# A change to a kernel

A Trainium2 kernel in Tile. Each change is traced through the code before it is run; then its result is given, and at the end why.

## The reference

~~~python
import math
import jax, jax.numpy as jnp
from jax import lax
import numpy as np
D_MODEL = 1024
BATCH = 1
SEQ = 512
DEPTH = 2
FOX_HEADS = 8
FOX_HEAD_DIM = 64
DIFF_HEADS = 4
DIFF_HEAD_DIM = 64
DIFF_V_DIM = 2 * DIFF_HEAD_DIM
FOX_WIDTH = FOX_HEADS * FOX_HEAD_DIM
DIFF_WIDTH = DIFF_HEADS * DIFF_V_DIM
MIX_WIDTH = FOX_WIDTH + DIFF_WIDTH
D_FF = 2816
Q_BLOCK = 128
ROPE_THETA = 10000.0
NORM_EPS = 1e-5
FFN_RES_WEIGHT = 0.5
IN_SPLITS = [FOX_WIDTH, FOX_WIDTH, FOX_WIDTH, FOX_HEADS,
             2 * DIFF_HEADS * DIFF_HEAD_DIM, 2 * DIFF_HEADS * DIFF_HEAD_DIM, DIFF_WIDTH]
IN_COLS = int(sum(IN_SPLITS))
IN_OFFSETS = [int(v) for v in np.cumsum(IN_SPLITS)[:-1]]
kernel_name = "hymba_fox_diffattn_macaron"
def _rmsnorm(x, gain):
    x32 = x.astype(jnp.float32)
    y = x32 * lax.rsqrt(jnp.mean(x32 * x32, axis=-1, keepdims=True) + NORM_EPS)
    return (y * gain.astype(jnp.float32)).astype(x.dtype)
def _swiglu(h, w_gate_up, w_down):
    g, u = jnp.split(h @ w_gate_up, 2, axis=-1)
    return (jax.nn.silu(g) * u) @ w_down
def _rope_tables(seq, dim):
    inv_freq = 1.0 / (ROPE_THETA ** (jnp.arange(0, dim, 2, dtype=jnp.float32) / dim))
    pos = jnp.arange(seq, dtype=jnp.float32)
    freqs = pos[:, None] * inv_freq[None, :]
    emb = jnp.concatenate([freqs, freqs], axis=-1)
    return jnp.cos(emb), jnp.sin(emb)
def _apply_rope(t, cos, sin):
    t32 = t.astype(jnp.float32)
    t1, t2 = jnp.split(t32, 2, axis=-1)
    rot = jnp.concatenate([-t2, t1], axis=-1)
    return (t32 * cos + rot * sin).astype(t.dtype)
def _causal_block_attention(q_f, k_f, v_f, cum_f, q_d, k_d, v_d, lam):
    B, Hf, S, Df = q_f.shape
    Hd, Dh = q_d.shape[1], q_d.shape[-1]
    Dv = v_d.shape[-1]
    nb = S // Q_BLOCK
    qf_blk = jnp.moveaxis(q_f.reshape(B, Hf, nb, Q_BLOCK, Df), 2, 0)
    cf_blk = jnp.moveaxis(cum_f.reshape(B, Hf, nb, Q_BLOCK), 2, 0)
    qd_blk = jnp.moveaxis(q_d.reshape(B, Hd, 2, nb, Q_BLOCK, Dh), 3, 0)
    k_pos = jnp.arange(S)
    scale_f = Df ** -0.5
    scale_d = Dh ** -0.5
    def one_block(args):
        qf, cf, qd, blk = args
        q_pos = blk * Q_BLOCK + jnp.arange(Q_BLOCK)
        causal = k_pos[None, :] <= q_pos[:, None]
        s_f = jnp.einsum('bhqd,bhkd->bhqk', qf, k_f).astype(jnp.float32) * scale_f
        s_f = s_f + cf[..., :, None] - cum_f[..., None, :]
        s_f = jnp.where(causal, s_f, -jnp.inf)
        p_f = jax.nn.softmax(s_f, axis=-1)
        o_f = jnp.einsum('bhqk,bhkd->bhqd', p_f.astype(v_f.dtype), v_f)
        s_d = jnp.einsum('bhcqd,bhckd->bhcqk', qd, k_d).astype(jnp.float32) * scale_d
        s_d = jnp.where(causal, s_d, -jnp.inf)
        p_d = jax.nn.softmax(s_d, axis=-1)
        a_d = p_d[:, :, 0] - lam * p_d[:, :, 1]
        o_d = jnp.einsum('bhqk,bhkd->bhqd', a_d.astype(v_d.dtype), v_d)
        return o_f, o_d
    o_f, o_d = lax.map(one_block, (qf_blk, cf_blk, qd_blk, jnp.arange(nb)))
    o_f = jnp.moveaxis(o_f, 0, 2).reshape(B, Hf, S, Df)
    o_d = jnp.moveaxis(o_d, 0, 2).reshape(B, Hd, S, Dv)
    return o_f, o_d
def _hybrid_mixer(h, w_in, forget_bias, lq1, lk1, lq2, lk2, subln, w_out, lambda_init):
    B, S, _ = h.shape
    proj = h @ w_in
    fq, fk, fv, ff, dq, dk, dv = jnp.split(proj, IN_OFFSETS, axis=-1)
    to_heads_f = lambda t: t.reshape(B, S, FOX_HEADS, FOX_HEAD_DIM).transpose(0, 2, 1, 3)
    q_f, k_f, v_f = to_heads_f(fq), to_heads_f(fk), to_heads_f(fv)
    log_f = jax.nn.log_sigmoid((ff + forget_bias).astype(jnp.float32))
    cum_f = jnp.cumsum(log_f.transpose(0, 2, 1), axis=-1)
    to_heads_d = lambda t: t.reshape(B, S, DIFF_HEADS, 2, DIFF_HEAD_DIM).transpose(0, 2, 3, 1, 4)
    cos, sin = _rope_tables(S, DIFF_HEAD_DIM)
    q_d = _apply_rope(to_heads_d(dq), cos, sin)
    k_d = _apply_rope(to_heads_d(dk), cos, sin)
    v_d = dv.reshape(B, S, DIFF_HEADS, DIFF_V_DIM).transpose(0, 2, 1, 3)
    lam = (jnp.exp(jnp.sum(lq1.astype(jnp.float32) * lk1.astype(jnp.float32)))
           - jnp.exp(jnp.sum(lq2.astype(jnp.float32) * lk2.astype(jnp.float32)))
           + lambda_init)
    o_f, o_d = _causal_block_attention(q_f, k_f, v_f, cum_f, q_d, k_d, v_d, lam)
    o_d = _rmsnorm(o_d, subln) * (1.0 - lambda_init)
    o_f = o_f.transpose(0, 2, 1, 3).reshape(B, S, FOX_WIDTH)
    o_d = o_d.transpose(0, 2, 1, 3).reshape(B, S, DIFF_WIDTH)
    return jnp.concatenate([o_f, o_d], axis=-1) @ w_out
def setup_inputs(seed: int = 0) -> dict:
    key = jax.random.key(seed)
    ks = jax.random.split(key, 20)
    nrm = lambda k, shape, fan_in: jax.random.normal(k, shape, jnp.float32) * fan_in ** -0.5
    gain = lambda k, shape: 1.0 + 0.02 * jax.random.normal(k, shape, jnp.float32)
    return {
        "x": jax.random.normal(ks[0], (BATCH, SEQ, D_MODEL), jnp.float32),
        "ffn1_norm": gain(ks[1], (DEPTH, D_MODEL)),
        "ffn1_w_gate_up": nrm(ks[2], (DEPTH, D_MODEL, 2 * D_FF), D_MODEL),
        "ffn1_w_down": nrm(ks[3], (DEPTH, D_FF, D_MODEL), D_FF),
        "mix_norm": gain(ks[4], (DEPTH, D_MODEL)),
        "w_in": nrm(ks[5], (DEPTH, D_MODEL, IN_COLS), D_MODEL),
        "forget_bias": jax.random.uniform(ks[6], (DEPTH, FOX_HEADS), jnp.float32, 1.0, 4.0),
        "lambda_q1": 0.1 * jax.random.normal(ks[7], (DEPTH, DIFF_HEAD_DIM), jnp.float32),
        "lambda_k1": 0.1 * jax.random.normal(ks[8], (DEPTH, DIFF_HEAD_DIM), jnp.float32),
        "lambda_q2": 0.1 * jax.random.normal(ks[9], (DEPTH, DIFF_HEAD_DIM), jnp.float32),
        "lambda_k2": 0.1 * jax.random.normal(ks[10], (DEPTH, DIFF_HEAD_DIM), jnp.float32),
        "diff_subln": gain(ks[11], (DEPTH, DIFF_V_DIM)),
        "w_out": nrm(ks[12], (DEPTH, MIX_WIDTH, D_MODEL), MIX_WIDTH),
        "ffn2_norm": gain(ks[13], (DEPTH, D_MODEL)),
        "ffn2_w_gate_up": nrm(ks[14], (DEPTH, D_MODEL, 2 * D_FF), D_MODEL),
        "ffn2_w_down": nrm(ks[15], (DEPTH, D_FF, D_MODEL), D_FF),
        "final_norm": gain(ks[16], (D_MODEL,)),
    }
def reference(x, ffn1_norm, ffn1_w_gate_up, ffn1_w_down, mix_norm, w_in, forget_bias,
              lambda_q1, lambda_k1, lambda_q2, lambda_k2, diff_subln, w_out,
              ffn2_norm, ffn2_w_gate_up, ffn2_w_down, final_norm):
    for layer in range(DEPTH):
        lambda_init = 0.8 - 0.6 * math.exp(-0.3 * layer)
        x = x + FFN_RES_WEIGHT * _swiglu(_rmsnorm(x, ffn1_norm[layer]),
                                         ffn1_w_gate_up[layer], ffn1_w_down[layer])
        x = x + _hybrid_mixer(_rmsnorm(x, mix_norm[layer]), w_in[layer], forget_bias[layer],
                              lambda_q1[layer], lambda_k1[layer], lambda_q2[layer],
                              lambda_k2[layer], diff_subln[layer], w_out[layer], lambda_init)
        x = x + FFN_RES_WEIGHT * _swiglu(_rmsnorm(x, ffn2_norm[layer]),
                                         ffn2_w_gate_up[layer], ffn2_w_down[layer])
    return _rmsnorm(x, final_norm)
_drawn_inputs = setup_inputs
def setup_inputs(seed=0):
    import zlib
    import numpy as np
    out = dict(_drawn_inputs(seed))
    spreads = {}
    factors = {'ffn1_norm': 4.097,
     'lambda_q2': 4.713,
     'diff_subln': 16.326,
     'ffn2_norm': 5.817,
     'final_norm': 8.139,
     'mix_norm': 2.762}
    for name, (base, spread) in spreads.items():
        noise = np.random.default_rng([zlib.crc32(name.encode()), seed]).standard_normal(out[name].shape)
        drawn = base * np.exp(spread * noise) if base else spread * noise
        out[name] = __import__('jax').numpy.asarray(drawn.astype(out[name].dtype))
    for name, factor in factors.items():
        out[name] = (out[name] * factor).astype(out[name].dtype)
    return out
~~~

## The kernel

This version passes the check below. Parts that the changes do not touch are left out, as marked.

~~~python
import math
from contextlib import ExitStack
import concourse.bass as bass
import concourse.tile as tile
from concourse import mybir
from concourse._compat import with_exitstack
F32 = mybir.dt.float32
F32R = mybir.dt.float32r
BF16 = mybir.dt.bfloat16
AF = mybir.ActivationFunctionType
ALU = mybir.AluOpType
AX = mybir.AxisListType
P = 128
S = 512
D = 1024
KT = D // P
KP = KT // 2
FF = 2816
DEPTH = 2
FOX_H = 8
DIFF_H = 4
NB = S // P
EPS = 1e-5
WARM = 10
V_BANKS = "aaab"
LAG = 1
LEAD = 70
TARGET = [128, 228, 280, 334, 380, 466, 478, 512, 520, 552, 564, 594, 612]
PARTS_OF = [(256, 512, 512, 512, 512, 512)] + [(512, 512, 256, 512, 512, 512)] * (2 * DEPTH - 1)
BLOCKS = ("11", "12", "21", "22")
B11, B21, B22, T1, T2, T3, T4 = range(7)
XFORM = {"1": B11, "2": B21, "3": B22, "4": T4, "5": T1, "6": T2, "7": T3}
STEADY = "1562734"
FIRST = "1256374"
def rf(t):
    return t.bitcast(F32)
@with_exitstack
def trunk(ctx, tc, xT, x, gains, gain_row, w_gu, w_dn, w_in, w_ff, w_out, fbias, lams, subln, consts, rope, out):
    nc = tc.nc
    act, dve, pool, pe, sp = nc.scalar, nc.vector, nc.gpsimd, nc.tensor, nc.sync
    const = ctx.enter_context(tc.tile_pool(name="const", bufs=1))
    sb = ctx.enter_context(tc.tile_pool(name="sb", bufs=1))
    sm = ctx.enter_context(tc.tile_pool(name="sm", bufs=4))
    ps = ctx.enter_context(tc.tile_pool(name="ps", bufs=1, space=bass.MemoryType.PSUM))
    dram = ctx.enter_context(tc.tile_pool(name="dram", bufs=2, space=bass.MemoryType.DRAM))
    turn = {}
    def nxt(key, n):
        i = turn.get(key, 0)
        turn[key] = i + 1
        return i % n
    def psum(tag, name=None):
        return ps.tile([P, S], F32, tag=tag, name=name or f"ps_{tag}", bufs=3 if tag == "a" else 5)
    def home(tag, shape, dt, name):
        return sb.tile(shape, dt, tag=tag, name=name, bufs=1)
    def t_tile(shape, dt, name, i=None):
        return home(f"t{nxt('t', 6) if i is None else i}", shape, dt, name)
    step = [1024]
    def split(src, hi, lo):
        act.copy(out=hi, in_=src)
        dve.tensor_tensor(out=lo, in0=src, in1=rf(hi), op=ALU.subtract)
        return hi, lo
    def split_w(src, hi, lo):
        w = min(step[0], src.shape[-1])
        for o in range(0, src.shape[-1], w):
            split(src[:, o:o + w], hi[:, o:o + w], lo[:, o:o + w])
        return hi, lo
    def ring_tile(tag, cols):
        g = home(tag, [P, 2, 1024], F32R, "wg")
        return g[:, 0, :cols], g[:, 1, :cols]
    def raw_tile(tag, cols, src):
        t = home(tag, [P, 1024], F32, "raw")
        w = min(step[0], cols)
        for o in range(0, cols, w):
            sp.dma_start(out=t[:, o:o + w], in_=src[:, o:o + w])
        return t[:, :cols]
    RING = ("G4", "G3", "G2", "G0", "G1")
    MIX = ("G1", "G2", "G0")
    stream = []
    busy = set()
    def forms(order, groups, cols, where, ring0):
# ... lines 81 to 85 left out
        last = {"11": ("2", "6"), "12": ("3",), "22": ("4",), "5": ("5", "6"), "7": ("7",)}
        def get(b, h, must=True):
            if (b, h) in raw:
                return raw[b, h]
# ... lines 90 to 123 left out
    def gu_units(n, c, order, i):
        groups = PARTS_OF[n][c] // 256
        base = sum(8 if w == 512 else 4 for w in PARTS_OF[n][:c])
        tags = {("11", 0): "R0", ("11", 1): "R1", ("7", 0): "R2", ("22", 0): "V0", ("7", 1): "V1",
                ("22", 1): "V2", ("12", 0): "V3", ("12", 1): "V4", ("5", 0): "s0", ("5", 1): "s1"}
        if groups == 1:
            tags = {(b, 0): tags[b, 1] for b in ("11", "7", "22", "12", "5")}
        return forms(order, groups, 1024, lambda b, h: (
            tags.get((b, h)), w_gu[n, base + BLOCKS.index(b) * groups + h] if b in BLOCKS else None), i)
    def dn_units(n, c, order, i):
        cols = PARTS_OF[n][c] // 256 * 512
        base = sum(PARTS_OF[n][:c]) // 256 * 4 * 512
        tags = {"11": "s2", "7": "R2", "22": "V0", "12": "V3", "5": "s0"}
        def where(b, h):
            src = None
            if b in BLOCKS:
                o = base + BLOCKS.index(b) * cols
                src = w_dn[n, o * P:(o + cols) * P].rearrange("(p s) -> p s", p=P)
            return tags.get(b), src
        return forms(order, 1, cols, where, i)
    def plain(src, raw_tag, tag):
        got = []
        def need():
            if not got and raw_tag not in busy:
                busy.add(raw_tag)
                got.append(raw_tile(raw_tag, 1024, src))
        def make():
            need()
            busy.discard(raw_tag)
            if tag is None:
                w = xt_[len_x.pop(0)]
                return split(got[0], w[:, 0:1024], w[:, 1024:2048])
            return split(got[0], *ring_tile(tag, 1024))
        return tag, 3, need, make
    NCH = len(PARTS_OF[0])
    PARTS = [("u", 0)]
# ... lines 160 to 162 left out
    def part_order(kind, c):
        return FIRST if (kind, c) == ("u", 0) else STEADY
    xt_ = [None] * KP
    len_x = list(range(KP)) * DEPTH
    OUT_K = (4, 5, 6, 7, 0, 1, 2)
# ... lines 168 to 182 left out
    def ensure(n):
        while len(ready) < n and pos[0] < len(stream):
            tag, _, _, make = stream[pos[0]]
            if tag in live:
                return
            pos[0] += 1
            if tag is not None:
                live.add(tag)
            ready.append((tag, make()))
            for i, (_, early, need, _) in enumerate(stream[pos[0]:pos[0] + 9]):
                if i < early and running:
                    need()
    def next_w(ahead=4, keep=False):
        live.discard(now[0])
        ensure(1 + ahead)
        tag, w = ready.pop(0)
        now[0] = None if keep else tag
        return w
    gains_sb = const.tile([P, 7, KT], F32, name="gains_sb")
    ngains = const.tile([P, 7, KT], F32, name="ngains")
    warm_in = const.tile([P, 5], BF16, name="warm_in")
    pool.memset(warm_in, 0.0)
    zero = const.tile([P, 1], F32, name="zero")
# ... lines 206 to 211 left out
    ident = const.tile([P, P], F32, name="ident")
    identb = const.tile([P, P], BF16, name="identb")
    maskw = const.tile([P, S], BF16, name="maskw")
    maskb = maskw[:, S - P:S]
    ones = const.tile([P, P], F32R, name="ones")
    eps_t = const.tile([P, 1], F32, name="eps_t")
    subln_sb = const.tile([P, DEPTH], F32, name="subln_sb")
    fb_sb = const.tile([P, DEPTH, NB, FOX_H], F32, name="fb_sb")
    pt3 = [const.tile([P, 256], F32R, name=f"pt3_{j}") for j in range(2)]
    xs = [const.tile([P, D], F32, name=f"x{t}") for t in range(NB)]
# ... lines 222 to 234 left out
    def refine(y, v, t):
        dve.tensor_tensor(out=t, in0=v, in1=y, op=ALU.mult)
        dve.tensor_tensor(out=t, in0=t, in1=y, op=ALU.mult)
        dve.tensor_scalar(out=t, in0=t, scalar1=-0.5, scalar2=1.5, op0=ALU.mult, op1=ALU.add)
        dve.tensor_tensor(out=y, in0=y, in1=t, op=ALU.mult)
    norm = {}
    def squares(half):
        if "ss" not in norm:
            norm["ss"] = sm.tile([P, NB], F32, tag="ss", name="ss", bufs=2)
        for t in (2 * half, 2 * half + 1):
            sq = home("s2", [P, 1024], F32, "sq")
            act.activation(out=sq, in_=xs[t], func=AF.Square, accum_out=norm["ss"][:, t:t + 1])
    def half_squares(ts, c):
        if "s2" not in norm:
            norm["s2"] = sm.tile([P, 2, NB], F32, tag="ss", name="ss2", bufs=2)
        for t in ts:
            sq = home("s2", [P, S], F32, "sq")
            act.activation(out=sq, in_=xs[t][:, c * S:(c + 1) * S], func=AF.Square,
                           accum_out=norm["s2"][:, c, t:t + 1])
    def rms(ss=None):
        st = sm.tile([P, 4, NB], F32, tag="nst", name="nst", bufs=2)
# ... lines 256 to 265 left out
        norm["rc"], norm["nr"] = rc, nr
    def turn_x(half, kp, tag=None):
        p = psum(tag or "ab"[nxt("turn", 2)], "ps_t")
        for e in range(2):
            for j in range(2):
                k = 2 * kp + e
                pe.transpose(p[:, e * 256 + j * P:e * 256 + (j + 1) * P],
                             xs[2 * half + j][:, k * P:(k + 1) * P], ident)
        return p.rearrange("p (e s) -> p e s", e=2)
    opened = set()
    def prep_plain(n, half, kp, src=None):
        src = turn_x(half, kp) if src is None else src
        if kp not in opened:
            opened.add(kp)
            xt_[kp] = home(f"XA{kp}", [P, 4 * S], F32R, f"XA{kp}")
        for e in range(2):
            g = gains_sb[:, n, 2 * kp + e:2 * kp + e + 1]
            o = e * S + half * 256
            hi, lo = xt_[kp][:, o:o + 256], xt_[kp][:, 2 * S + o:2 * S + o + 256]
            act.activation(out=hi, in_=src[:, e], func=AF.Copy, scale=g)
            dve.scalar_tensor_tensor(out=lo, in0=src[:, e], scalar=g, in1=rf(hi), op0=ALU.mult, op1=ALU.subtract)
    bt = {}
    def form_tiles(i, name):
        return home(f"XA{i}", [P, 2, 4, 256], F32R, name), home(f"XB{i}", [P, 2, 3, 256], F32R, name)
    def form(xf, f, ts):
        t, i = (xf[0], f) if f < 4 else (xf[1], f - 4)
        return t[:, 0, i, ts], t[:, 1, i, ts]
    def form_split(t, ws, i0, i1):
        split(ws, t[:, 0, i0:i1], t[:, 1, i0:i1])
    def prep_forms(n, half, kp, src=None):
        src = turn_x(half, kp) if src is None else src
        g = [gains_sb[:, n, 2 * kp + e:2 * kp + e + 1] for e in range(2)]
        ng = ngains[:, n, 2 * kp:2 * kp + 1]
        if half == 0:
            b = bt[kp] = t_tile([P, 2, 256], F32, "bt", kp)
            for e in range(2):
                act.activation(out=b[:, e], in_=src[:, e], func=AF.Copy, scale=g[e])
            xt_[kp] = form_tiles(kp, f"xf{kp}")
            form_split(xt_[kp][0], b, 0, 2)
            return
        b = bt.pop(kp)
        w = home(f"w{kp % 2}", [P, 5, 256], F32, "ws")
        act.activation(out=w[:, 0], in_=src[:, 1], func=AF.Copy, scale=g[1])
        dve.scalar_tensor_tensor(out=w[:, 1], in0=src[:, 0], scalar=ng, in1=b[:, 0], op0=ALU.mult, op1=ALU.add)
        dve.scalar_tensor_tensor(out=w[:, 3], in0=src[:, 0], scalar=ng, in1=w[:, 0], op0=ALU.mult, op1=ALU.add)
        rest(w, b[:, 1])
        form_split(xt_[kp][0], w[:, 0:2], 2, 4)
        form_split(xt_[kp][1], w[:, 2:5], 0, 3)
    def rest(w, b21):
        dve.scalar_tensor_tensor(out=w[:, 2], in0=w[:, 1], scalar=-1.0, in1=w[:, 0], op0=ALU.mult, op1=ALU.subtract)
        dve.scalar_tensor_tensor(out=w[:, 4], in0=w[:, 2], scalar=-1.0, in1=b21, op0=ALU.mult, op1=ALU.subtract)
    def mm3(p, lhs, rhs, start, stop, again=False):
        (lh, ll), (rh, rl) = lhs, rhs
        pe.matmul(p, lh, rh, start=start, stop=False, skip_group_check=again)
        pe.matmul(p, lh, rl, start=False, stop=False, skip_group_check=again)
        pe.matmul(p, ll, rh, start=False, stop=stop, skip_group_check=again)
# ... lines 322 to 335 left out
    def banks(tag, name):
        return [psum(tag, name) for p in range(2)]
# ... lines 338 to 345 left out
        def keep(nm, p, src):
            t = tl[nm][p] = t_tile([P, S], F32, nm, spots[nm][p])
            act.copy(out=t[:, 0:cols], in_=src[:, 0:cols])
# ... lines 349 to 352 left out
            def w(nm):
                return tl[nm][p][:, cs]
# ... lines 355 to 393 left out
        for kp in range(cols // 256):
# ... lines 395 to 422 left out
    def down(order, after, yf, x_done):
        pa, own = banks("b", "ps_c"), {}
        kps = len(yf)
        def upd(t, half, src, scale):
            xc = xs[t][:, half * S:(half + 1) * S]
            dve.scalar_tensor_tensor(out=xc, in0=src, scalar=scale, in1=xc, op0=ALU.mult, op1=ALU.add)
# ... lines 429 to 444 left out
        for i, q in enumerate(order):
# ... lines 446 to 451 left out
            product(q, 0, kps, S, yf, pp, done)
            for f in after.pop(i, ()):
                f()
            x_done(q)
    def ffn(n, pieces, x_done, first=None):
        hs, yf = {}, {}
        def turned(c):
            yf[c] = []
            fs = turn_h(PARTS_OF[n][c], hs.pop(c), (("X", 2), ("X", 3)) if c == NCH - 1 else ("y0", "y1"), yf[c])
            return {1 + i: [f] for i, f in enumerate(fs)}
        for kind, c in PARTS:
            if (kind, c) == ("u", 0) and first:
                hs[c] = first()
            elif kind == "u":
                after = pieces if c == 0 else turned(c - 1)
                if c == 1 and first:
                    after = {2: after.pop(1), **pieces}
                hs[c] = gate_up(PARTS_OF[n][c], c, part_order(kind, c), after)
            else:
                after = turned(NCH - 1) if c == NCH - 2 else {}
                down(STEADY, after, yf.pop(c), x_done if c == NCH - 1 else lambda q: None)
    side = {}
    LENT = ("s0", "s1", "s2", "V0", "V1", "V2", "V3", "V4")
    def mixer_loads(l):
        rt = home("V4", [P, 2, S], F32, "rope")
        lt = t_tile([P, 7, 64], F32, "lt")
        tri_f = home("V1", [P, S], F32, "tri_f")
        side.update(rope=rt, lt=lt, tri_f=tri_f)
        with tc.issue_after(norm["mark"].ins):
            act.dma_start(out=rt, in_=rope)
            act.dma_start(out=lt[:, 0:4], in_=lams[l:l + 1].partition_broadcast(P))
            act.dma_start(out=lt[:, 6], in_=w_ff[l])
            act.dma_start(out=tri_f, in_=consts[:, 2 * P:2 * P + S])
    def mixer(l, n_next, mid):
        lam_init = 0.8 - 0.6 * math.exp(-0.3 * l)
        busy.update(LENT)
        xg = []
        for k in range(KT):
            xk, o = xt_[k // 2], (k % 2) * S
            xg.append((xk[:, o:o + S], xk[:, 2 * S + o:3 * S + o]))
        rope_t = [side["rope"][:, i] for i in range(2)]
        lt, tri_f = side["lt"], side["tri_f"]
        wf = lt[:, 6].rearrange("p (k h) -> p k h", h=FOX_H)
        tri = home("V2", [P, S], F32R, "tri")
        pg = [home(f"G{3 + i}", [P, 2048], F32, f"pg{i}") for i in range(2)]
        PR = {3: 0, 2: 512, 1: 896, 0: 1152}
        def pr_tile(u, qb):
            w = (qb + 1) * P
            return pg[u % 2][:, PR[qb]:PR[qb] + w]
        def pm_tile():
            return pg[nxt("pm", 2)][:, 1280:1792]
        def pair():
            t = home(f"s{nxt('pair', 3)}", [P, 2, S], F32R, "pair")
            return t[:, 0], t[:, 1]
        ys = [home(f"y{i}", [P, 8, S], F32R, f"y{i}") for i in range(2)]
        bb = [home(f"b{i}", [P, S], F32, f"bb{i}") for i in range(2)]
        def y_pair(i):
            return ys[i // 4][:, i % 4], ys[i // 4][:, 4 + i % 4]
# ... lines 510 to 512 left out
        ls = sm.tile([P, 2], F32, tag="ls", name="ls", bufs=1)
        dve.tensor_reduce(out=ls, in_=lp, axis=AX.X, op=ALU.add)
        nlam = sm.tile([P, 1], F32, tag="nlam", name="nlam", bufs=1)
        sub_s = sm.tile([P, 1], F32, tag="sub_s", name="sub_s", bufs=1)
        dve.tensor_scalar(out=sub_s, in0=subln_sb[:, l:l + 1], scalar1=1.0 - lam_init, scalar2=None, op0=ALU.mult)
        HH = 2 * FOX_H
        wfs = sm.tile([P, KT, HH], F32R, tag="wfs", name="wfs", bufs=1)
# ... lines 520 to 523 left out
        def finish_norm():
            p = psum("b")
            pe.matmul(p, rf(ones), nrm.pop("dg"), start=True, stop=True)
            rb = nrm["rb"] = bb[0]
            act.copy(out=rb, in_=p)
            for i in range(2):
                dve.tensor_tensor(out=rope_t[i], in0=rope_t[i], in1=rb, op=ALU.mult)
            exl = sm.tile([P, 2], F32, tag="exl", name="exl", bufs=1)
            with tc.issue_after(norm["root"].ins):
                act.activation(out=exl, in_=ls, func=AF.Exp)
            dve.tensor_scalar(out=nlam, in0=exl[:, 1:2], scalar1=exl[:, 0:1], scalar2=-lam_init,
                              op0=ALU.subtract, op1=ALU.add)
        def diag():
            dg = t_tile([P, S], F32, "dg")
            for b in range(NB):
                db, r = dg[:, b * P:(b + 1) * P], norm["rc"][:, b:b + 1]
                if b < 2:
                    dve.tensor_scalar(out=db, in0=ident, scalar1=r, scalar2=None, op0=ALU.mult)
                else:
                    act.mul(out=db, in_=ident, mul=r)
            return dg
        def v_mm():
            pv = [psum(c) for c in V_BANKS]
            for b in range(4):
                wh, wl = next_w(2)
                for kk in range(2):
                    k = 2 * b + kk
                    sl = slice(kk * S, (kk + 1) * S)
                    xh, xl = xg[k]
                    for t in range(NB):
# ... lines 554 to 560 left out
        def diff_v():
            rc = norm["rc"]
            yield from v_mm()
            pv = nrm.pop("pv")
            for t in range(NB):
                vh, vl = y_pair(t)
                act.activation(out=vh, in_=pv[t], func=AF.Copy, scale=rc[:, t:t + 1])
                dve.scalar_tensor_tensor(out=vl, in0=pv[t], scalar=rc[:, t:t + 1], in1=rf(vh),
                                         op0=ALU.mult, op1=ALU.subtract)
                vd.append((vh, vl))
# ... lines 571 to 583 left out
        cum_d = dram.tile([FOX_H, S], F32, name="cum_d")
        def gates():
# ... lines 586 to 594 left out
            NZ = NB * FOX_H
# ... lines 596 to 620 left out
            for t in range(NB):
                for j in range(2):
                    pe.matmul(pc[0:FOX_H, t * P:S], sh[:, j, t, :], tri[:, 0:S - t * P],
                              start=t == 0 and j == 0, stop=t == NB - 1 and j == 1)
            cs = t_tile([P, S], F32, "cs")
            act.copy(out=cs[0:FOX_H], in_=pc[0:FOX_H])
# ... lines 627 to 629 left out
        SCALE = -0.125
        def split_q(t):
            qkt = [home(f"XB{nxt('qk', KP)}", [P, 3, S], F32R, "qk") for _ in range(2)]
            q1 = [t[:, 2] for t in qkt]
            for m in range(2):
                own = slice(64 * m, 64 * m + 64)
                oth = slice(64 - 64 * m, P - 64 * m)
                act.mul(out=q1[m][own], in_=t[own], mul=SCALE)
                dve.scalar_tensor_tensor(out=q1[m][oth], in0=t[own], scalar=SCALE, in1=rf(q1[m][own]),
                                         op0=ALU.mult, op1=ALU.subtract)
            return q1, qkt
        def split_k(t, qkt):
            kk = []
            for m in range(2):
                k_ = qkt[m][:, 0:2]
                dup = t_tile([P, S], F32, "kdup")
                for half in range(2):
                    sp.dma_start(out=dup[64 * half:64 * half + 64], in_=t[64 * m:64 * m + 64])
                act.copy(out=k_[:, 0], in_=dup)
                dve.tensor_tensor(out=k_[:, 1], in0=dup, in1=rf(k_[:, 0]), op=ALU.subtract)
                kk.append(k_)
            return kk
        def evict(name, c, p, res):
# ... lines 653 to 656 left out
                dve.tensor_tensor(out=b_, in0=p, in1=rope_t[1], op=ALU.mult)
                dve.tensor_tensor(out=t, in0=p, in1=rope_t[0], op=ALU.mult)
                for q in range(4):
                    o = (q ^ 1) * 32
                    sp.dma_start(out=c_[q * 32:(q + 1) * 32], in_=b_[o:o + 32])
                dve.tensor_tensor(out=t, in0=t, in1=c_, op=ALU.add)
            else:
                dve.tensor_tensor(out=t, in0=p, in1=nrm["rb"], op=ALU.mult)
            if c == 0:
                res.extend(split_q(t))
            else:
                res[1] = split_k(t, res[1])
        wait = []
        def first_proj(name, turn, prep):
            res = []
            ensure(3)
            tag = ready[0][0]
            ws, ps_ = [next_w(2, keep=True), next_w(1)], [psum("a") for _ in range(2)]
            def mms(c, ks):
                for k in ks:
                    sl = slice(k * P, (k + 1) * P)
                    mm3(ps_[c], (ws[c][0][:, sl], ws[c][1][:, sl]), xg[k], k == 0, k == KT - 1)
            mms(0, range(4))
            mms(1, range(2))
            turn()
            mms(1, range(2, 4))
            prep()
            mms(0, range(4, KT))
            live.discard(tag)
            nrm["dg"] = diag()
            mms(1, range(4, KT))
            wait.extend((name, c, ps_[c], res) for c in range(2))
            qk[name] = res
        def proj(name):
            res = []
            for c in range(2):
                wh, wl = next_w(2 if name != ("f", 3) else 1 - c)
                p = psum("a")
                for k in range(KT):
                    sl = slice(k * P, (k + 1) * P)
                    mm3(p, (wh[:, sl], wl[:, sl]), xg[k], k == 0, k == KT - 1)
                    if wait and k == 1:
                        finish_norm()
                        while wait:
                            evict(*wait.pop(0))
                    yield 3
                evict(name, c, p, res)
            qk[name] = res
        units = [("d", h) for h in range(DIFF_H)] + [("f", h) for h in range(FOX_H)]
        probs = [[] for _ in units]
        def scores(q1, kk, m, qb, masked):
            n = (qb + 1) * P
            w = max(n, 256)
            p = psum("b")
            lq = q1[m][:, qb * P:n]
            pe.matmul(p[:, 0:w], lq, kk[m][:, 0, 0:w], start=True, stop=False)
            pe.matmul(p[:, 0:w], lq, kk[m][:, 1, 0:w], start=False, stop=not masked)
            if masked:
                pe.matmul(p[:, qb * P:n], identb, maskb, start=False, stop=True)
            return p
        cbs = {}
        def softmax_step(u, qb):
            kind, h = units[u]
            n = (qb + 1) * P
            st = sm.tile([P, 6], F32, tag="st", name="st", bufs=6)
            if kind == "d":
                q1, kk = qk[("d", h)]
                pm = []
                for m in range(2):
                    p = scores(q1, kk, m, qb, False)
                    e = pr_tile(u, qb) if m == 0 else pm_tile()
                    dve.tensor_tensor_reduce(out=e[:, 0:n], in0=p[:, 0:n], in1=maskw[:, S - n:S], op0=ALU.add,
# ... lines 729 to 738 left out
            else:
                q1, kk = qk[("f", h // 2)]
                if qb == 0:
                    cbs[h] = rope_t[h % 2]
                    sp.dma_start(out=cbs[h], in_=cum_d[h:h + 1, :].partition_broadcast(P))
                p = scores(q1, kk, h % 2, qb, True)
                e = pr_tile(u, qb)
                dve.tensor_tensor_reduce(out=e, in0=p[:, 0:n], in1=cbs[h][:, 0:n], op0=ALU.add, op1=ALU.min,
# ... lines 747 to 773 left out
        def split_o(i, u):
            oh, ol = y_pair(i)
            act.copy(out=oh, in_=u)
            dve.tensor_tensor(out=ol, in0=u, in1=rf(oh), op=ALU.subtract)
            ovt[i] = (oh, ol)
# ... lines 779 to 806 left out
                def stats():
                    pq = psum("b")
                    pe.matmul(pq[0:32], ones[:, 0:32], sh_, start=True, stop=False)
                    pe.matmul(pq[0:32], ones[:, 0:32], sl_, start=False, stop=True)
                    act.activation(out=vv[32 * h:32 * h + 32], in_=pq[0:32], func=AF.Identity, scale=1.0 / P,
                                   bias=eps_t[0:32])
                    if h == DIFF_H - 1:
                        diff_norm()
# ... lines 815 to 826 left out
        def diff_norm():
            v_d = dram.tile([DIFF_H, S], F32, name="v_d")
            ms_d = dram.tile([DIFF_H, S], F32, name="ms_d")
# ... lines 830 to 838 left out
            def one(h):
                rbd = t_tile([P, S], F32, "rbd")
                sp.dma_start(out=rbd, in_=ms_d[h:h + 1, :].partition_broadcast(P))
                u = t_tile([P, S], F32, "ou")
                dve.scalar_tensor_tensor(out=u, in0=ov[h], scalar=sub_s, in1=rbd, op0=ALU.mult, op1=ALU.mult)
                split_o(4 + h, u)
# ... lines 845 to 847 left out
        GROUPS = [(t, c) for t in range(2) for c in range(2)]
        def take_wo(k):
            if k not in wo:
                wo[k] = next_w(0, keep=True)
            return wo[k]
        def out_mm(p, g, half, k, first, last):
            (t, c), (wh, wl) = g, wo[k]
            ts = slice((2 * half + t) * P, (2 * half + t + 1) * P)
            oh, ol = ovt[k]
            sl = slice(c * S, (c + 1) * S)
            mm3(p, (oh[:, ts], ol[:, ts]), (wh[:, sl], wl[:, sl]), first, last)
        def out_add(p, g, half):
            t, c = g
            xc = xs[2 * half + t][:, c * S:(c + 1) * S]
            dve.tensor_tensor(out=xc, in0=p, in1=xc, op=ALU.add)
        po1 = {}
        def out_early():
            for i, k in enumerate(early):
                take_wo(k)
                for g in GROUPS[:3]:
                    if i == 0:
                        po1[g] = psum("a")
                    out_mm(po1[g], g, 0, k, i == 0, False)
                    yield 3
            g = GROUPS[3]
            po1[g] = psum("b")
            for i, k in enumerate(early):
                out_mm(po1[g], g, 0, k, i == 0, False)
                yield 3
            take_wo(2)
            for g in GROUPS:
                out_mm(po1[g], g, 0, 2, False, False)
                yield 3
        def out_rest():
# ... lines 882 to 887 left out
            for g in GROUPS:
                out_mm(po1[g], g, 0, 3, False, True)
                out_add(po1[g], g, 0)
            GR2 = [(t, c) for c in range(2) for t in range(2)]
            po2 = {g: psum("a" if i < 3 else "b") for i, g in enumerate(GR2)}
            for k in (4, 5, 6, 7):
                for g in GR2:
                    out_mm(po2[g], g, 1, k, k == 4, False)
            for kp in range(KP):
                prep_forms(n_next, 0, kp)
            squares(0)
            for k in (3, 1):
                for g in GR2:
                    out_mm(po2[g], g, 1, k, False, False)
            for g in GR2:
                for k in (0, 2):
                    out_mm(po2[g], g, 1, k, False, k == 2)
                out_add(po2[g], g, 1)
            live.difference_update(MIX)
        def run(g):
            for _ in g:
                pass
        early = [4, 5, 6, 7, 0, 1]
        def filler():
            yield from proj(("d", 1))
            yield from diff_v()
            yield from proj(("d", 2))
            gt = gates()
            for w in gt:
                if w == 0:
                    break
                yield w
            for p_, n in ((proj(("d", 3)), 3), (proj(("f", 0)), 3)):
                for _ in range(n):
                    yield next(p_)
                next(gt)
                yield from p_
            yield from fox_v()
            for j in range(1, 4):
                yield from proj(("f", j))
            yield from out_early()
        first_proj(("d", 0), *mid)
        fill = filler()
        done = [0]
        def fill_to(n):
            while done[0] < n:
                w = next(fill, None)
                if w is None:
                    return
                done[0] += w
        fill_to(LEAD)
        target = [LEAD] + TARGET
        for s in range(4 * len(units) + 5 + LAG):
            u, i = divmod(s, 4)
            def pace(j):
                a = target[min(u, len(target) - 1)]
                b = target[min(u + 1, len(target) - 1)]
                fill_to(a + (b - a) * (3 * i + j) / 12)
            now, later[:] = list(later[:1]), later[1:]
            v, kb = divmod(s - 4 - LAG, 4)
# ... lines 948 to 959 left out
        while later:
            later.pop(0)()
        run(fill)
        out_rest()
    last_ = {}
    def tail(q):
        gr, st = last_.get("gr"), last_.get("st")
        def cols(c):
            return slice(c * S, (c + 1) * S)
        def sq(t, c):
            j = t_tile([P, S], F32, "sq")
            act.activation(out=j, in_=xs[t][:, cols(c)], func=AF.Square, accum_out=st[:, c, t:t + 1])
        def finish(t0, early):
            ts = slice(t0, t0 + 2)
            w, r, v = st[:, 2, ts], st[:, 3, ts], st[:, 4, ts]
            dve.tensor_tensor(out=w, in0=st[:, 0, ts], in1=st[:, 1, ts], op=ALU.add)
            act.activation(out=r, in_=w, func=AF.Sqrt, scale=1.0 / D, bias=last_["eps"])
            dve.tensor_scalar(out=v, in0=w, scalar1=1.0 / D, scalar2=EPS, op0=ALU.mult, op1=ALU.add)
            dve.reciprocal(out=r, in_=r)
            dve.tensor_tensor(out=w, in0=v, in1=r, op=ALU.mult)
            dve.tensor_tensor(out=w, in0=w, in1=r, op=ALU.mult)
            dve.tensor_scalar(out=w, in0=w, scalar1=-0.5, scalar2=1.5, op0=ALU.mult, op1=ALU.add)
            dve.tensor_tensor(out=r, in0=r, in1=w, op=ALU.mult)
            for t in (t0, t0 + 1):
                for c in (1, 0):
                    xc = xs[t][:, cols(c)]
                    if c == early:
                        act.activation(out=xc, in_=xc, func=AF.Copy, scale=r[:, t - t0:t - t0 + 1])
                    else:
                        dve.scalar_tensor_tensor(out=xc, in0=xc, scalar=r[:, t - t0:t - t0 + 1], in1=gr[:, cols(c)],
                                                 op0=ALU.mult, op1=ALU.mult)
                    sp.dma_start(out=out[t * P:(t + 1) * P, cols(c)], in_=xc)
        def early_half(t, c):
            sq(t, c)
            pool.tensor_tensor(out=xs[t][:, cols(c)], in0=xs[t][:, cols(c)], in1=gr[:, cols(c)], op=ALU.mult)
        if q == "1":
            gr = last_["gr"] = home("XA0", [P, D], F32, "gr")
            sp.dma_start(out=gr, in_=gain_row.partition_broadcast(P))
            last_["st"] = sm.tile([P, 5, NB], F32, tag="fst", name="fst", bufs=1)
            with tc.issue_after(norm["mark"].ins):
                act.activation(out=zero, in_=zero, func=AF.Sqrt)
            eps_z = last_["eps"] = sm.tile([P, 1], F32, tag="nlam", name="eps_z", bufs=1)
            dve.tensor_scalar(out=eps_z, in0=zero, scalar1=EPS, scalar2=None, op0=ALU.add)
        elif q == "7":
            for t in (0, 1):
                early_half(t, 0)
        elif q == "3":
            for t in (2, 3):
                early_half(t, 1)
            for t in (2, 3):
                sq(t, 0)
            finish(2, 1)
        elif q == "4":
            for t in (0, 1):
                sq(t, 1)
            finish(0, 0)
    held = []
    def to_next(prep, first, q):
        if q == "1":
            opened.clear()
            first()
        elif q == "2":
            half_squares((0, 1), 0)
        elif q == "7":
            for kp in (0, 1):
                prep(0, kp, None)
            half_squares((2, 3), 1)
        elif q == "3":
            held[:] = [turn_x(1, 2, "a"), turn_x(1, 3, "b")]
        elif q == "4":
            for kp in (0, 1):
                prep(1, kp, turn_x(1, kp, "b"))
            half_squares((2, 3), 0)
    def rest_turn(tag):
        held.extend(turn_x(0, kp, tag) for kp in (2, 3))
    def rest_prep(prep):
        for kp in (2, 3):
            prep(0, kp, held.pop(0))
    def rest_of(prep):
        s1 = [turn_x(0, kp, "a") for kp in (2, 3)]
        for kp in (2, 3):
            prep(0, kp, s1[kp - 2])
    def second_rest(prep):
        for kp in (2, 3):
            prep(1, kp, held.pop(0))
    def sums():
        half_squares((0, 1), 1)
        rms()
    xf = home("y0", [P, KP, 2, S], F32, "xin")
    def load_xt(half, kp):
        hs = slice(half * 256, half * 256 + 256)
        sp.dma_start(out=xf[:, kp, :, hs], in_=xT[:, kp, :, hs])
    pool.tensor_scalar(out=ngains, in0=gains_sb, scalar1=-1.0, scalar2=None, op0=ALU.mult)
    FIRST_W = ("R2", "V0", "V1", "V2")
    busy.update(FIRST_W)
    w0 = []
# ... lines 1056 to 1059 left out
    for kp in range(1, KP):
        load_xt(0, kp)
        w0.append(raw_tile(FIRST_W[kp], 1024, w_gu[0, kp]))
    for kp in range(KP):
        load_xt(1, kp)
    running.append(True)
    def first_part():
        g3 = home("y1", [P, KP, 3, 256], F32, "g3")
        w5 = [home(t, [P, 5, 256], F32, "ws") for t in ("w0", "w1", "G0", "G1")]
        pg = [psum("ab"[t // 2], "ps_g") for t in range(NB)]
        acc = t_tile([P, S], F32, "acc", 4)
        def gained(kp, e, half):
            if half == 0:
                return g3[:, kp, e]
            return g3[:, kp, 2] if e == 0 else w5[kp][:, 0]
        def part(half, kp):
            for e in range(2):
                act.activation(out=gained(kp, e, half), in_=xf[:, kp, e, half * 256:half * 256 + 256], func=AF.Copy,
                               scale=gains_sb[:, 0, 2 * kp + e:2 * kp + e + 1])
        def mms(half, kp):
            for e in range(2):
                for j in range(2):
                    pe.matmul(pg[2 * half + j], gained(kp, e, half)[:, j * P:(j + 1) * P],
                              w0[kp][:, e * S:(e + 1) * S], start=kp + e == 0, stop=kp == KP - 1 and e == 1)
        def square(half, kp):
            ts = slice(half * 256, half * 256 + 256)
            for e in range(2):
                k = 2 * kp + e
                sq = acc[:, ts] if k == 0 else t_tile([P, 256], F32, "sq", 2 + k % 2)
                act.activation(out=sq, in_=xf[:, kp, e, ts], func=AF.Square)
                if k:
                    dve.tensor_tensor(out=acc[:, ts], in0=acc[:, ts], in1=sq, op=ALU.add)
        def half_forms(kp):
            xt_[kp] = form_tiles(kp, f"xf{kp}")
            form_split(xt_[kp][0], g3[:, kp, 0:2], 0, 2)
        def other_forms(kp):
            w, b12 = w5[kp], g3[:, kp, 2]
            dve.tensor_tensor(out=w[:, 1], in0=g3[:, kp, 0], in1=b12, op=ALU.subtract)
            dve.tensor_tensor(out=w[:, 3], in0=w[:, 0], in1=b12, op=ALU.subtract)
            rest(w, g3[:, kp, 1])
            form_split(xt_[kp][0], w[:, 0:2], 2, 4)
            form_split(xt_[kp][1], w[:, 2:5], 0, 3)
        for kp in range(KP):
            part(0, kp)
            mms(0, kp)
        for kp in range(KP):
            half_forms(kp)
            square(0, kp)
        for kp in range(KP):
# ... lines 1109 to 1111 left out
        for kp in range(KP):
            square(1, kp)
        ensure(2)
        mms(1, 0)
        mms(1, 1)
        p = psum("a")
        for b in range(NB):
            pe.matmul(p[:, b:b + 1], acc[:, b * P:(b + 1) * P], rf(ones[:, 0:1]), start=True, stop=True)
        for kp in (2, 3):
            mms(1, kp)
        busy.difference_update(FIRST_W)
        for kp in (0, 1):
# ... lines 1124 to 1130 left out
            h = hs[t // 2][t % 2]
            act.activation(out=h, in_=pg[t][:, 0:256], func=AF.Silu, scale=rc[:, t:t + 1])
        for t in range(NB):
            h = hs[t // 2][t % 2]
            dve.scalar_tensor_tensor(out=h, in0=pg[t][:, 256:512], scalar=rc[:, t:t + 1], in1=h,
                                     op0=ALU.mult, op1=ALU.mult)
        for kp in (2, 3):
            other_forms(kp)
        return hs
    def load_x():
        for t in range(NB):
            sp.dma_start(out=xs[t], in_=x[t * P:(t + 1) * P, :])
    pieces = {4: [load_x]}
    for l in range(DEPTH):
        n = 3 * l + 1
        plain_ = lambda half, kp, src, n=n: prep_plain(n, half, kp, src)
        forms_ = lambda half, kp, src, n=n: prep_forms(n + 1, half, kp, src)
        nforms_ = lambda half, kp, src, n=n: prep_forms(n + 2, half, kp, src)
        ffn(2 * l, pieces, lambda q, l=l: to_next(plain_, lambda: mixer_loads(l), q), None if l else first_part)
        second_rest(plain_)
        def prep():
            rest_prep(plain_)
            sums()
        mixer(l, n + 1, (lambda: rest_turn("b"), prep))
        pieces = {0: [lambda: [forms_(1, kp, None) for kp in (0, 1)]],
                  1: [lambda: [forms_(1, kp, None) for kp in (2, 3)], lambda: squares(1), rms]}
        if l < DEPTH - 1:
            ffn(2 * l + 1, pieces, lambda q: to_next(nforms_, lambda: None, q))
            pieces = {0: [lambda f=nforms_: rest_of(f)], 1: [lambda f=nforms_: second_rest(f), sums]}
        else:
            ffn(2 * l + 1, pieces, tail)
def _consts(np):
    c = np.zeros((P, P + 640), np.float32)
    i = np.arange(P)
    c[i, i] = 1.0
    c[:, P:2 * P] = np.where(i[None, :] <= i[:, None], 0.0, 1e30)
    c[:, 2 * P:2 * P + S] = (np.arange(S)[None, :] >= i[:, None]).astype(np.float32)
    inv = (1.0 / (np.float32(10000.0) ** (np.arange(0, 64, 2, dtype=np.float32) / np.float32(64)))).astype(np.float32)
    fr = (np.arange(S, dtype=np.float32)[:, None] * inv[None, :]).astype(np.float32)
    cos, sin = np.cos(fr).T.astype(np.float32), np.sin(fr).T.astype(np.float32)
    r = np.stack([np.concatenate([cos] * 4), np.concatenate([sin, -sin] * 2)], 1)
    return c, np.ascontiguousarray(r, np.float32)
def kernel(**inp):
# ... lines 1174 to 1178 left out
    def by_k(w):
        *b, K, N = w.shape
        w = w.reshape(*b, K // P, P, N // P, P)
        nb = len(b)
        return w.transpose(*range(nb), nb + 2, nb + 1, nb, nb + 3)
# ... lines 1184 to 1186 left out
    g = [a[n][l] for l in range(DEPTH) for n in ("ffn1_norm", "mix_norm", "ffn2_norm")] + [a["final_norm"]]
    arrays["gains"] = con(np.stack(g).reshape(7, KT, P).transpose(2, 0, 1))
    def blocks(w, cols):
        w = w.reshape(-1, 2, P, 2, cols)
        return [w[:, e, :, c] for c in range(2) for e in range(2)]
    gu, dn = [], []
    for l in range(DEPTH):
        for j in (1, 2):
            chunks = PARTS_OF[2 * l + j - 1]
            col0 = [sum(chunks[:i]) for i in range(len(chunks))]
            wg, wd = a[f"ffn{j}_w_gate_up"][l], a[f"ffn{j}_w_down"][l]
            parts = []
            for c0, w in zip(col0, chunks):
                both = np.stack([wg[:, c0:c0 + w], wg[:, FF + c0:FF + c0 + w]], 1)
                if l + j == 1 and c0 == 0:
                    parts.append(both.reshape(KP, 2, P, S).transpose(0, 2, 1, 3).reshape(KP, P, 1024))
                    continue
# ... lines 1204 to 1218 left out
    def v_blocks(w):
        return w.reshape(DEPTH, 4, 2, P, 512).transpose(0, 1, 3, 2, 4).reshape(DEPTH, 4, P, 1024)
    def qk_blocks(q, k):
        b = np.stack([by_k(q), by_k(k)], 2)
        return b.reshape(DEPTH, 8, P, 1024)
# ... lines 1224 to 1228 left out
    arrays["fbias"] = con(np.tile(a["forget_bias"][:, None, :], (1, NB, 1)))
# ... lines 1230 to 1233 left out
    aps = [nc.dram_tensor(n, v.shape, mybir.dt.from_np(v.dtype), kind="ExternalInput").ap()
           for n, v in arrays.items()]
    aps.append(nc.dram_tensor("out", (S, D), F32, kind="ExternalOutput").ap())
# ... lines 1237 to 1242 left out
~~~

## The check

Each version is built for the chip and then run in the instruction-level simulator with its race detector on. The run must end, and the outputs must be finite and agree with the reference within bounds. A version can fail by a data race, a semaphore race, a deadlock, NaN or inf, wrong values, a read of memory that it has not written, or a refusal by the build. The simulator fills memory that was never written with NaN and refuses most reads of bytes that still belong to an earlier tile. Tile gives a tile its slot at its first write; tiles of one tag take their slots in the order in which the code first writes them, while other ready work may be reordered; a deadlock over slots is found when the kernel is built.

## Change 1, to the kernel above

~~~diff
--- before.py
+++ after.py
@@ -482,7 +482,7 @@
             act.dma_start(out=lt[:, 0:4], in_=lams[l:l + 1].partition_broadcast(P))
             act.dma_start(out=lt[:, 6], in_=w_ff[l])
             act.dma_start(out=tri_f, in_=consts[:, 2 * P:2 * P + S])
-    def mixer(l, n_next, mid):
+    def mixer(l, n_next, prep):
         lam_init = 0.8 - 0.6 * math.exp(-0.3 * l)
         busy.update(LENT)
         xg = []
@@ -672,19 +672,27 @@
             ensure(3)
             tag = ready[0][0]
             ws, ps_ = [next_w(2, keep=True), next_w(1)], [psum("a") for _ in range(2)]
-            def mms(c, ks):
+            def mms(c, ks, ts):
                 for k in ks:
                     sl = slice(k * P, (k + 1) * P)
-                    mm3(ps_[c], (ws[c][0][:, sl], ws[c][1][:, sl]), xg[k], k == 0, k == KT - 1)
-            mms(0, range(4))
-            mms(1, range(2))
-            turn()
-            mms(1, range(2, 4))
-            prep()
-            mms(0, range(4, KT))
+                    mm3(ps_[c][:, ts], (ws[c][0][:, sl], ws[c][1][:, sl]), [x_[:, ts] for x_ in xg[k]],
+                        k == 0 and ts.start == 0, k == KT - 1, True)
+            h0, h1 = slice(0, 256), slice(256, S)
+            mms(0, range(4), h0)
+            s1 = [turn(1, kp) for kp in (0, 1)]
+            mms(1, range(4), h0)
+            for kp in (0, 1):
+                prep(1, kp, s1[kp])
+            s0 = [turn(0, kp) for kp in (2, 3)]
+            mms(0, range(4), h1)
+            for kp in (2, 3):
+                prep(0, kp, s0[kp - 2])
+            mms(1, range(4), h1)
+            sums()
+            mms(0, range(4, KT), slice(0, S))
             live.discard(tag)
             nrm["dg"] = diag()
-            mms(1, range(4, KT))
+            mms(1, range(4, KT), slice(0, S))
             wait.extend((name, c, ps_[c], res) for c in range(2))
             qk[name] = res
         def proj(name):
@@ -926,7 +934,7 @@
             for j in range(1, 4):
                 yield from proj(("f", j))
             yield from out_early()
-        first_proj(("d", 0), *mid)
+        first_proj(("d", 0), lambda half, kp: turn_x(half, kp, "b"), prep)
         fill = filler()
         done = [0]
         def fill_to(n):
@@ -1014,7 +1022,7 @@
                 sq(t, 1)
             finish(0, 0)
     held = []
-    def to_next(prep, first, q):
+    def to_next(prep, first, q, late=False):
         if q == "1":
             opened.clear()
             first()
@@ -1027,14 +1035,9 @@
         elif q == "3":
             held[:] = [turn_x(1, 2, "a"), turn_x(1, 3, "b")]
         elif q == "4":
-            for kp in (0, 1):
+            for kp in () if late else (0, 1):
                 prep(1, kp, turn_x(1, kp, "b"))
             half_squares((2, 3), 0)
-    def rest_turn(tag):
-        held.extend(turn_x(0, kp, tag) for kp in (2, 3))
-    def rest_prep(prep):
-        for kp in (2, 3):
-            prep(0, kp, held.pop(0))
     def rest_of(prep):
         s1 = [turn_x(0, kp, "a") for kp in (2, 3)]
         for kp in (2, 3):
@@ -1146,12 +1149,9 @@
         plain_ = lambda half, kp, src, n=n: prep_plain(n, half, kp, src)
         forms_ = lambda half, kp, src, n=n: prep_forms(n + 1, half, kp, src)
         nforms_ = lambda half, kp, src, n=n: prep_forms(n + 2, half, kp, src)
-        ffn(2 * l, pieces, lambda q, l=l: to_next(plain_, lambda: mixer_loads(l), q), None if l else first_part)
+        ffn(2 * l, pieces, lambda q, l=l: to_next(plain_, lambda: mixer_loads(l), q, True), None if l else first_part)
         second_rest(plain_)
-        def prep():
-            rest_prep(plain_)
-            sums()
-        mixer(l, n + 1, (lambda: rest_turn("b"), prep))
+        mixer(l, n + 1, plain_)
         pieces = {0: [lambda: [forms_(1, kp, None) for kp in (0, 1)]],
                   1: [lambda: [forms_(1, kp, None) for kp in (2, 3)], lambda: squares(1), rms]}
         if l < DEPTH - 1:
~~~

### Trace

1. The hunks in diff order.
 - `mixer(l, n_next, prep)`: the third parameter becomes one function in place of the pair `mid`.
 - `first_proj`: `mms` takes a column slice `ts`. k = 0..3 is done in halves `h0` = 0:256 and `h1` = 256:512 of the two "a" banks. `turn` is called for (1,0), (1,1), (0,2), (0,3); `prep` likewise; then `sums()`. k = 4..7 is done over 0:512.
 - The call passes `lambda half, kp: turn_x(half, kp, "b")` and `prep`.
 - `to_next` gains `late=False`. With it true, phase "4" skips `prep(1, 0)` and `prep(1, 1)`.
 - `rest_turn` and `rest_prep` are deleted.
 - In the layer loop, the first ffn passes `True`, the local `prep` goes, and `plain_` goes to `mixer`.

2. Names. Does each call resolve? `plain_` is `lambda half, kp, src, n=n`, so `prep(1, kp, s1[kp])` fits. The default pins n per layer. `sums` and `turn_x` belong to `trunk`, and `sums` is bound before the loop calls `mixer`. `first_proj` names a parameter `turn`, which hides the dict `turn` only inside itself; `nxt` keeps its own closure on the dict, and the old version hid it the same way. `rest_turn`, `rest_prep` and `mid` have no other printed use. The other `to_next(nforms_, lambda: None, q)` omits `late` and takes False. The names resolve.

3. Does `xg` capture valid tiles now that two preps move? At "1", `opened.clear()`. At "7", `prep(0, kp, None)` for kp 0 and 1 opens `XA0` and `XA1` and writes half 0. `second_rest(plain_)` runs before `mixer` and opens `XA2` and `XA3` with half 1. So all four `xt_` entries are new tiles when `xg.append((xk[:, o:o + S], ...))` runs. The later `prep(1, 0)` finds `kp in opened` and writes the same tile. Closed by `if kp not in opened`.

4. Who writes each moving column before its first read?
 - `prep_plain` puts hi at `o = e * S + half * 256` and lo at `2 * S + o`. `xg[k]` is hi at (k%2)·512 and lo at 1024 + (k%2)·512, sliced again by `ts`.
 - `mms(0, range(4), h0)`: k = 0 reads tile 0, hi columns 0:256, and lo 1024:1280. Half 0 from "7" wrote both. k = 3 reads tile 1, hi 512:768, written with e = 1.
 - `mms(1, range(4), h0)` reads the same.
 - `mms(0, range(4), h1)`: k = 0 reads hi 256:512, written by `prep(1, 0, s1[0])`, which stands before it. k = 3 reads hi 768:1024, from `prep(1, 1, s1[1])`.
 - k = 4..7 over 0:512 reads tiles 2 and 3: half 1 from `second_rest`, half 0 from `prep(0, kp, s0[kp - 2])`, both emitted earlier.
 Writers and readers share one tile on disjoint or ordered columns, and Tile tracks those dependences. No unwritten column remains.

5. Index check on `s1[kp]` and `s0[kp - 2]`: kp 0,1 gives 0,1; kp 2,3 gives 0,1. `turn(1, 0)` transposes `xs[2]` and `xs[3]`, columns 0:256. `turn(0, 3)` takes `xs[0]` and `xs[1]`, columns 768:1024. These are the pairings `prep_plain` expects. The residual rows are complete, since every `down` update is emitted before `mixer` starts. Part of `down` is left out, but the old code turned the same rows no later than this.

6. Accumulation: `start` is `k == 0 and ts.start == 0`. For bank c the trips are:
 - k = 0, h0: the first of the three matmuls has start True on 0:256; the other two add.
 - k = 1..3, h0: all add.
 - k = 0, h1: start False on columns 256:512, never written in this tile.
 Does that add stale data? The Trainium skill's PSUM page says the first matmul flag clears the written bits of the whole 2 KiB bank over the written quadrants, whichever bytes it writes, and a matmul without the flag overwrites where the bit is clear. The output has 128 partitions, so all four quadrants are cleared. Hence `lh·rh` at h1 overwrites, and `lh·rl` and `ll·rh` add.
 - k = 1..3, h1: add. k = 4..7 over 0:512: `start` False, all bits set, add. k = 7 has stop True over the whole bank.
 Had start been raised again at h1 it would have cleared the h0 bits and lost k = 0..3; the `ts.start == 0` term prevents it. Each column gets k = 0..7, three products each, once.

7. Could an h1 matmul go out before the bank's start matmul? Only PE order separates them. The h1 operand comes from `prep(1, 0)`, whose source is a transpose emitted after `mms(0, range(4), h0)`. The h0 operand was produced by the earlier "7" prep on the same two engines, and the weights are shared. The Trainium skill states that matmuls start and complete in program order. The h0 one becomes ready earlier, from an earlier line. A possibility with no printed path to it.

8. Checks: the last argument `True` becomes `skip_group_check` on all three matmuls, so the two column groups and the whole-width tail are not judged as one group. Operands: stationary 128 columns, moving 256 or 512 columns of float32r, output 256 or 512 fp32 inside one bank. `(rh, rl) = rhs` unpacks the list of two. All legal.

9. PSUM slots. Tag "a" has 3 slots: `ps_` holds two, and `held[0]` is released by `second_rest`, emitted before. Tag "b" has 5: the sequence adds s1 (two) and s0 (two), four in all. Can a transpose wait for something behind it on PE? Older "b" tiles (`pa`, `held[1]`) are read by ACT or DVE lines emitted earlier, and their matmuls stand earlier too. The s1 tiles are released by `act.activation(out=hi...)` and the DVE `lo`, which need nothing later on PE. The four fit in five slots even with no release between them. No cycle.

10. Weight ring. `ensure(3)`, `next_w(2, keep=True)` and `next_w(1)` keep their order, and `live.discard(tag)` still follows every `mms(0, ...)`. A split made by those calls waits only for matmuls emitted before it. The preps for (1,0) and (1,1) now sit behind those splits on ACT and DVE. Does a split need a matmul that needs those preps? The first such matmul is `mms(0, range(4), h1)`, after the slot choice, and `ws[0]` stays live until its last use. The ring closes without a loop.

11. Norm order. "2" gives (0,1) c = 0, "7" gives (2,3) c = 1, "4" still gives (2,3) c = 0 outside the skipped loop, and `sums()` gives (0,1) c = 1, then `rms()`. Eight entries of `norm["s2"]`, all written. `diag()` reads `norm["rc"]` after `sums()`. Part of `rms` is left out; its call still precedes `diag` and `finish_norm`. Its `s2` scratch follows the same sequence, and `busy.update(LENT)` is still earlier.

12. `held`: filled with two at "3" and emptied by `second_rest`. No one extends it now, and the next ffn assigns with `held[:] =`. `rest_of` and the late `second_rest` for `nforms_` are unaffected. Both layers and both uses balance.

13. Weighing. No step followed a fault to a failure. The riskiest new access is the h1 matmul with k = 0 and no start flag on never-written columns; the bank-wide clear made by `k == 0 and ts.start == 0` closes it. The remaining doubt is how the scheduler orders the disjoint halves and what the omitted lines hold. The forecast is that the version passes.

Verdict before the run: it passes the check (chance of passing: 88 in 100).

### Result

The version passed the check. It also gave the right result on a Trainium2 chip.

## Why change 1 passed

A near version gave wrong values:

~~~text
output 0 (1, 512, 1024): relative error 7.927e-01 (under 2e-2 is asked for); farthest at (0, 12, 727): -27.436243057250977 for 7.760134696960449
~~~

From that version to this one:

~~~diff
--- before.py
+++ after.py
@@ -677,5 +677,5 @@
                     sl = slice(k * P, (k + 1) * P)
                     mm3(ps_[c][:, ts], (ws[c][0][:, sl], ws[c][1][:, sl]), [x_[:, ts] for x_ in xg[k]],
-                        k == 0, k == KT - 1, True)
+                        k == 0 and ts.start == 0, k == KT - 1, True)
             h0, h1 = slice(0, 256), slice(256, S)
             mms(0, range(4), h0)
~~~

The change splits the k = 0..3 accumulation of each "a" bank into columns 0:256 and then 256:512. The place most likely to break is the first h1 matmul. If it started a new group, it would disturb the half already summed in the same bank.

The line that keeps it right is `k == 0 and ts.start == 0`. Only the first h0 matmul carries the start. The Trainium skill's PSUM page gives the deciding rule: a first matmul clears the written bits of the whole 2 KiB bank over the quadrants it writes, and clears no data. A matmul without the flag overwrites where the bit is clear and adds where it is set. So at h1 the k = 0 product `lh·rh` overwrites and everything later adds.

The near version has `k == 0`, so it starts again at h1 and clears the bits of 0:256. The next matmuls there are k = 4 of `slice(0, S)`. Their first product overwrites, so k = 0..3 is lost for 256 of 512 positions of q and k of the first diff head, in both layers. The values stay finite but wrong, which fits the relative error 7.927e-01. The message names no matmul, but this is the only line that differs. `skip_group_check` was True in both versions.

The trace in hindsight. The forecast was right. Step 6 decided it; it also foretold the near version's loss of k = 0..3 under a second start. Step 7 left open whether an h1 matmul could be scheduled ahead of the start; the pass in the simulator and the right result on the chip show that the order built is sound. Step 9's argument about older "b" tiles rests partly on `down`, and step 11's on `rms`, both partly left out; the build and run settle both for this version.

To carry over. When an accumulation in one PSUM bank is split by columns and the earlier columns are still to be added to, check that no matmul after the first one issued in that bank and those quadrants carries the start flag, since on trn2 the flag clears the written bits of the whole bank in the quadrants it writes.
